# A change to a kernel

A Trainium2 kernel in raw Bass. Each change is traced through the code before it is run; then its result is given, and at the end why.

## The inputs

From the reference program:

~~~python
D_MODEL = 1024
BATCH = 1
SEQ = 512
DEPTH = 1
GRID_W = 64
MIX_WIDTH = D_MODEL
NA_HEADS = 8
NA_WIDTH = MIX_WIDTH // 2
NA_HEAD_DIM = NA_WIDTH // NA_HEADS
NA_WIN_ROWS = 8
NA_WIN_COLS = 16
HG_HEADS = 4
HG_WIDTH = MIX_WIDTH // 4
HG_VAL_DIM = HG_WIDTH // HG_HEADS
HG_KEY_DIM = 64
HG_KWIDTH = HG_HEADS * HG_KEY_DIM
HG_CHUNK = 64
MEM_TOKENS = 256
MEM_HEADS = 4
MEM_WIDTH = MIX_WIDTH // 4
MEM_HEAD_DIM = MEM_WIDTH // MEM_HEADS
IN_SPLITS = (NA_WIDTH, NA_WIDTH, NA_WIDTH,
             HG_KWIDTH, HG_KWIDTH, HG_KWIDTH,
             HG_WIDTH, HG_WIDTH,
             MEM_WIDTH)
IN_WIDTH = sum(IN_SPLITS)
PEER_HEADS = 8
PEER_NKEYS = 128
PEER_TOPK = 16
PEER_QDIM = 256
N_EXPERTS = PEER_NKEYS * PEER_NKEYS
PEER_BLOCK = 128
RMS_EPS = 1e-6
kernel_name = 'hybrid_natten_hgrn2_memxattn_peer_encoder'
_drawn_inputs = setup_inputs
def setup_inputs(seed: int = 0) -> dict:
    key = jax.random.key(seed)
    ks = jax.random.split(key, 16)
    nrm = lambda k, shape, scale: jax.random.normal(k, shape, jnp.float32) * scale
    return {
        'x': nrm(ks[0], (BATCH, SEQ, D_MODEL), 1.0),
        'mem': nrm(ks[1], (BATCH, MEM_TOKENS, D_MODEL), 1.0),
        'attn_norm_g': 1.0 + nrm(ks[2], (DEPTH, D_MODEL), 0.02),
        'w_in': nrm(ks[3], (DEPTH, D_MODEL, IN_WIDTH), D_MODEL ** -0.5),
        'na_rpb': nrm(ks[4], (DEPTH, NA_HEADS, 2 * NA_WIN_ROWS - 1, 2 * NA_WIN_COLS - 1), 0.1),
        'hg_lower_bound': nrm(ks[5], (2, DEPTH + 1, HG_KWIDTH), 0.1),
        'hg_out_norm_g': 1.0 + nrm(ks[6], (DEPTH, HG_WIDTH), 0.02),
        'mem_norm_g': 1.0 + nrm(ks[7], (DEPTH, D_MODEL), 0.02),
        'w_mem_kv': nrm(ks[8], (DEPTH, D_MODEL, 2 * MEM_WIDTH), D_MODEL ** -0.5),
        'w_out': nrm(ks[9], (DEPTH, MIX_WIDTH, D_MODEL), MIX_WIDTH ** -0.5),
        'ffn_norm_g': 1.0 + nrm(ks[10], (DEPTH, D_MODEL), 0.02),
        'peer_w_query': nrm(ks[11], (DEPTH, D_MODEL, PEER_HEADS * PEER_QDIM), D_MODEL ** -0.5),
        'peer_sub_keys': nrm(ks[12], (DEPTH, PEER_HEADS, 2, PEER_NKEYS, PEER_QDIM // 2), (PEER_QDIM // 2) ** -0.5),
        'peer_u': nrm(ks[13], (DEPTH, N_EXPERTS, D_MODEL), D_MODEL ** -0.5),
        'peer_v': nrm(ks[14], (DEPTH, N_EXPERTS, D_MODEL), 0.5),
        'final_norm_g': 1.0 + nrm(ks[15], (D_MODEL,), 0.02),
    }
def setup_inputs(seed=0):
    import zlib
    import numpy as np
    out = dict(_drawn_inputs(seed))
    spreads = {}
    factors = {'hg_out_norm_g': 13.135,
     'mem_norm_g': 5.814,
     'final_norm_g': 8.187,
     'na_rpb': 6.743,
     'ffn_norm_g': 3.519}
    for name, (base, spread) in spreads.items():
        noise = np.random.default_rng([zlib.crc32(name.encode()), seed]).standard_normal(out[name].shape)
        drawn = base * np.exp(spread * noise) if base else spread * noise
        out[name] = __import__('jax').numpy.asarray(drawn.astype(out[name].dtype))
    for name, factor in factors.items():
        out[name] = (out[name] * factor).astype(out[name].dtype)
    return out
~~~

## The kernel

This version passes the check below. Parts that the changes do not touch are left out, as marked.

~~~python
from contextlib import ExitStack
import numpy as np
import concourse.bass as bass
from concourse import mybir
F32 = mybir.dt.float32
F32R = mybir.dt.float32r
U32 = mybir.dt.uint32
ALU = mybir.AluOpType
ACT = mybir.ActivationFunctionType
AX = mybir.AxisListType
P = 128
T, D, MEM = 512, 1024, 256
NT, KD, MT = T // P, D // P, MEM // P
EPS = 1e-6
GRID_W = 64
ROWS = T // GRID_W
NA_HEADS, MEM_HEADS, HG_HEADS, HD = 8, 4, 4, 64
WIN = 16
MAXK = 3 * P
RING_SLOTS = 4
FILL_FIRST = 3
SCALE = float(HD) ** -0.5
CT_NAQ, CT_NAK, CT_NAV, CT_HGQ, CT_FF, CT_FB, CT_I, CT_G, CT_MQ = 0, 4, 8, 12, 14, 16, 18, 20, 22
LEVELS = 7
HPS = 2
PH, NKEYS, TOPK = 8, 128, 16
NEG = -3.0e38
# ... lines 28 to 37 stand in the diff
class Tally:
    def __init__(self, sem):
        self.sem, self.n = sem, 0
    def inc(self, ins):
        ins.then_inc(self.sem, 1)
        self.n += 1
        return self.n
def key_tiles(g):
# ... lines 46 to 83 left out
        kind, a, b, _ = job
# ... lines 85 to 107 left out
def build_mix(nc, dram, keep, psum):
# ... lines 109 to 113 left out
    HALVES = 3
# ... lines 115 to 117 left out
    with ExitStack() as ctx:
        def sb(name, shape, dt=F32):
            return ctx.enter_context(nc.sbuf_tensor(name, shape, dt))
        def sem(name):
            return ctx.enter_context(nc.semaphore(name))
# ... lines 123 to 131 left out
        w_hi = sb("w_hi1", [P, HALVES, KD // 2, P], F32R)
        w_lo = sb("w_lo1", [P, HALVES, KD // 2, P], F32R)
# ... lines 134 to 143 left out
        ss = sb("ss", [P, NT + MT])
# ... lines 145 to 172 left out
        s_sq, s_std, s_rstd, s_xn = sem("sumsq"), sem("std"), sem("rstd"), sem("xn_ready")
# ... lines 174 to 179 left out
        s_diag, s_osq, s_sil, s_fin = sem("diag"), sem("osq"), sem("sil"), sem("hg_fin")
        ev = {"act": act_ev, "dve": dve_ev}
        s_hhi, s_whi, s_wlo, s_half = sem("h_hi_r"), sem("w_hi_r"), sem("w_lo_r"), sem("half_used")
# ... lines 183 to 657 left out
def build_attention(nc, dram, keep, psum):
    PAIRS_NA, PAIRS = NA_HEADS // 2, (NA_HEADS + MEM_HEADS) // 2
    UNITS = PAIRS * 2 * NT
    NA_UNITS = PAIRS_NA * 2 * NT
    S_SLOTS, T_SLOTS, T_LAG, V_LAG = 5, 4, 4, 6
    with ExitStack() as ctx:
        def sb(name, shape, dt=F32):
            return ctx.enter_context(nc.sbuf_tensor(name, shape, dt))
        def sem(name):
            return ctx.enter_context(nc.semaphore(name))
        ident, x_sb, hg_out = keep["ident"], keep["x"], keep["hg_out"]
        h2hi, h2lo = keep["h2hi"], keep["h2lo"]
# ... lines 670 to 680 left out
        w_out = sb("w_out", [P, KD, D])
        h2 = keep["ring"][:, 0:NT * D].rearrange("p (n d) -> p n d", n=NT)
        ss = sb("ss2", [P, NT])
# ... lines 684 to 688 left out
        s_in, s_wo, s_u0 = sem("gain_in"), sem("wout_in"), sem("u_first_in")
        s_score, s_scaled, s_max, s_exp, s_inv, s_prob = (sem("score"), sem("scaled"), sem("nmax_ready"),
                                                          sem("exp_done"), sem("inv_ready"), sem("prob_ready"))
        s_turned, s_probT, s_pv, s_out, s_bm = (sem("turned"), sem("probT_ready"), sem("pv"), sem("mix_ready"),
                                                sem("bm_ready"))
        s_proj, s_x2, s_sq, s_std, s_rstd, s_h2 = (sem("proj"), sem("x2"), sem("sumsq2"), sem("std2_r"),
# ... lines 695 to 700 left out
        def width(u):
            return P * len(unit(u)[3])
        def rows(side):
            return slice(side * HD, side * HD + HD)
        @block.sync
        def _(sp):
            sp.dma_start(wmask[:], dram["window_masks"]).then_inc(s_mask, 16)
            sp.dma_start(x_sb[:], dram["x"].rearrange("(n p) d -> p n d", p=P)).then_inc(s_x, 16)
# ... lines 709 to 715 stand in the diff
                              ALU.add).then_inc(s_bm, 1)
        @block.gpsimd
        def _(pool):
            pool.wait_ge(s_bm, 1)
            masked_bias(pool, 1)
            for h in range(2, NA_HEADS):
                pool.wait_ge(s_scaled, NT * (h - 1))
                masked_bias(pool, h)
        def turned_h2(i, k):
            return psum[:, 4 + 2 * (i % 2) + k // 4, (k % 4) * P:(k % 4 + 1) * P]
        def h2_parts(eng, i):
            for k in range(KD):
                if k % 4 == 0 and eng is nc.scalar:
                    eng.wait_ge(s_hT, 2 * i + k // 4 + 1)
                src, c = turned_h2(i, k), slice(i * P, (i + 1) * P)
                if eng is nc.scalar:
                    eng.activation(h2hi[:, k, c], src, ACT.Identity, scale=gain[:, k:k + 1]).then_inc(s_hi, 1)
                else:
                    eng.wait_ge(s_hi, i * KD + (k // 4 + 1) * 4)
                    eng.scalar_tensor_tensor(h2lo[:, k, c], src, gain[:, k:k + 1], h2hi[:, k, c].bitcast(F32),
                                             ALU.mult, ALU.subtract).then_inc(s_lo, 1)
        @block.scalar
        def _(act):
            def exps(u):
                w = width(u)
                act.wait_ge(s_max, u + 1)
                act.activation(prob[:, u % S_SLOTS, 0:w], prob[:, u % S_SLOTS, 0:w], ACT.Exp, bias=nmax[:, u:u + 1],
                               accum_out=total[:, u:u + 1]).then_inc(s_exp, 1)
# ... lines 744 to 771 left out
        def _(dve):
# ... lines 773 to 775 left out
            def scaled_max(u):
# ... lines 777 to 781 left out
                dst = prob[:, u % S_SLOTS, 0:w]
# ... lines 783 to 832 left out
        def _(pe):
# ... lines 834 to 843 left out
            def turn(u):
# ... lines 845 to 850 left out
            def values(u):
# ... lines 852 to 883 left out
            for n in range(2 * NT):
                i, half = n // 2, slice((n % 2) * BANK, (n % 2) * BANK + BANK)
# ... lines 886 to 895 left out
def build_routing(nc, dram, keep, psum):
    HC = 2 * PH
    WSLOTS, SSLOTS = 3, 4
    with ExitStack() as ctx:
        def sb(name, shape, dt=F32):
            return ctx.enter_context(nc.sbuf_tensor(name, shape, dt))
        def sem(name):
            return ctx.enter_context(nc.semaphore(name))
        ident, chosen, acts = keep["ident"], keep["chosen"], keep["acts"]
        h2hi, h2lo, iota = keep["h2hi"], keep["h2lo"], keep["iota"]
        u_raw, u_hi, u_lo, gel = keep["u_raw"], keep["u_hi"], keep["u_lo"], keep["gel"]
        w_raw = sb("wq_raw", [P, WSLOTS, KD, P])
        w_hi = sb("wq_hi", [P, 2, KD, P], F32R)
        w_lo = sb("wq_lo", [P, 2, KD, P], F32R)
# ... lines 910 to 913 left out
        top_i = sb("top_i", [P, HC, NT, TOPK], U32)
# ... lines 915 to 917 left out
        place = sb("place", [P, PH, NT, TOPK], U32)
        place_ab = sb("place_ab", [P, 2, 2, NT, TOPK], U32)
# ... lines 920 to 926 left out
        s_whi, s_wlo = sem("wq_hi_r"), sem("wq_lo_r")
        s_u = [sem(f"u3_in{i}") for i in range(USLOTS)]
        s_uhi, s_ulo, s_act, s_gel = sem("u3_hi_r"), sem("u3_lo_r"), sem("act3_pe"), sem("gel3_r")
        s_ast = [sem("acts3_out0"), sem("acts3_out1")]
        s_q, s_qsb, s_s, s_ssb = sem("query_pe"), sem("query_sb"), sem("scores_pe"), sem("scores_sb")
        s_top, s_ab, s_eq, s_pick, s_red, s_cast = (sem("top_steps"), sem("ab_ready"), sem("eq_ready"),
                                                    sem("pick_ready"), sem("picked"), sem("top_cast"))
        s_gin, s_gexp, s_g, s_turn, s_out = (sem("gate_in"), sem("gate_exp"), sem("gate_steps"), sem("chosen_pe"),
                                             sem("chosen_sb"))
        block = ctx.enter_context(nc.Block())
        @block.sync
        def _(sp):
            for n in range(EARLY_ROUTING + 4):
                if n < HC:
                    if n >= WSLOTS:
                        sp.wait_ge(s_wlo, n - WSLOTS + 1)
# ... lines 943 to 949 stand in the diff
                    sp.dma_start(acts[m], gel[:, m % 2, :]).then_inc(s_ast[m % 2], 16)
            for i in range(2):
                sp.wait_ge(s_ast[i], 16 * (EARLY_ROUTING // 2))
            for i in range(USLOTS):
                sp.wait_ge(s_u[i], 16 * (EARLY_ROUTING // USLOTS))
        @block.scalar
        def _(act):
            def split_w(n):
# ... lines 958 to 960 left out
                act.copy(w_hi[:, n % 2, :, :], w_raw[:, n % WSLOTS, :, :]).then_inc(s_whi, 1)
            def split_u(n):
                if n >= USLOTS:
                    act.wait_ge(s_u[n % USLOTS], 16 * (n // USLOTS))
                if n >= 2:
                    act.wait_ge(s_act, n - 1)
                act.copy(u_hi[:, n % 2, :, :], u_raw[:, n % USLOTS, :, :]).then_inc(s_uhi, 1)
            act.dma_start(keysT[:], dram["sub_keys"]).then_inc(s_in, 16)
            act.dma_start(iota[:], dram["iota"]).then_inc(s_in, 16)
            split_u(0)
            split_u(1)
            split_w(0)
            split_w(1)
            for n in range(EARLY_ROUTING + 1):
                if n == EARLY_ROUTING:
# ... lines 976 to 1001 left out
        def key_numbers(eng, h):
            for c in range(2):
                dst = pick[:, h % 2, c, :, :].rearrange("p n (s a) -> p n s a", a=TOPK)
# ... lines 1005 to 1008 left out
        def rest_u(eng, n):
            if n >= 2:
                eng.wait_ge(s_act, n - 1)
            eng.wait_ge(s_uhi, n + 1)
            if n == 2:
                eng.wait_ge(s_ulo, 2)
            eng.tensor_tensor(u_lo[:, n % 2, :, :], u_raw[:, n % USLOTS, :, :], u_hi[:, n % 2, :, :].bitcast(F32),
                              ALU.subtract).then_inc(s_ulo, 1)
# ... lines 1017 to 1035 left out
        def _(dve):
# ... lines 1037 to 1064 left out
            for n in range(HC):
# ... lines 1066 to 1070 left out
                if n % 2:
# ... lines 1072 to 1087 left out
                    for c in range(2):
                        dst = pick[:, h % 2, c, :, :].rearrange("p n (s a) -> p n s a", a=TOPK)
# ... lines 1090 to 1106 left out
        def _(pe):
            for n in range(EARLY_ROUTING):
# ... lines 1109 to 1116 left out
                if n < HC:
                    pe.wait_ge(s_wlo, n + 1)
                    if n >= 2:
                        pe.wait_ge(s_qsb, n - 1)
                    for k in range(KD):
                        for a, b in ((w_hi, h2hi), (w_hi, h2lo), (w_lo, h2hi)):
                            last = pe.matmul(psum[:, n % 2, :], a[:, n % 2, k, :], b[:, k, :],
                                             start=(k == 0 and a is w_hi and b is h2hi), stop=(k == KD - 1 and a is w_lo))
                    last.then_inc(s_q, 1)
                if 1 <= n <= HC:
# ... lines 1127 to 1131 left out
                    for t in range(NT):
                        last = pe.matmul(psum[:, 2 + m % 2, t * P:(t + 1) * P], query[:, m % 2, t * P:(t + 1) * P],
# ... lines 1134 to 1136 left out
            for j in range(3):
                if j == 2:
                    pe.wait_ge(s_g, 3)
                for t in range(NT):
                    last = pe.transpose(psum[:, CHOSEN_BANKS[j], t * P:(t + 1) * P],
                                        found[:, j, t, :, :].rearrange("p h s -> p (h s)"), ident[:])
                last.then_inc(s_turn, 1)
def build_gates(nc, dram, keep, psum):
# ... lines 1145 to 1153 stand in the diff
        def sem(name):
# ... lines 1155 to 1160 stand in the diff
        s_hot_i, s_gated, s_hot_j = sem("hot_i_r"), sem("gated_r"), sem("hot_j_r")
        s_prod, s_moved = sem("gate_prod"), sem("gate_moved")
        s_st = keep["gates_out"]
# ... lines 1164 to 1169 stand in the diff
                eng.wait_ge(s, value)
        def over_chunks(eng, body):
            body(0)
            with eng.Fori(1, ITERS) as it:
# ... lines 1174 to 1206 stand in the diff
                                      ALU.is_equal).then_inc(ready, 1)
            def rest_u(turn, e):
                m = turn * USLOTS + e
                dve.wait_ge(s_act, m - 1)
# ... lines 1211 to 1226 stand in the diff
                for b in range(BATCHES):
# ... lines 1228 to 1234 stand in the diff
            def activations(turn, e):
                m = turn * USLOTS + e
                wait(pe, s_ulo, m - 1)
                wait(pe, s_gel, m - 1)
                for k in range(KD):
                    for a, b in ((u_hi, h2hi), (u_hi, h2lo), (u_lo, h2hi)):
                        last = pe.matmul(psum[:, 6 + e % 2, :], a[:, e % 2, k, :], b[:, k, :],
                                         start=(k == 0 and a is u_hi and b is h2hi), stop=(k == KD - 1 and a is u_lo))
                last.then_inc(s_act, 1)
            def body(it):
                for b in range(BATCHES):
                    batch = it * BATCHES + b
                    if b % 2 == 0:
                        activations(it, b // 2)
                    pe.wait_ge(s_gated, batch + 1)
                    pe.wait_ge(s_hot_j, batch + 1)
                    for q in range(QUADS):
                        wait(pe, s_moved, (batch - 1) * QUADS + q + 1)
                        for s in range(4):
                            last = pe.matmul(psum[:, q, s * P:(s + 1) * P], hot_j[:, b % 2, q * 4 + s, :],
# ... lines 1255 to 1260 stand in the diff
                m = turn * USLOTS + e
# ... lines 1262 to 1267 stand in the diff
                wait(act, s_ast[e % 2], (turn * (USLOTS // 2) + e // 2) * 16)
                act.activation(gel[:, e % 2, :], psum[:, 6 + e % 2, :], ACT.Gelu).then_inc(s_gel, 1)
            def body(it):
# ... lines 1271 to 1282 stand in the diff
                        act.wait_ge(s_prod, batch * QUADS + q + 1)
                        start = (b % HALF) * BATCH + q * 4
                        act.copy(chunk[:, half, :, start:start + 4],
                                 psum[:, q, :].rearrange("p (s i) -> p i s", s=4)).then_inc(s_moved, 1)
                    if b % HALF == HALF - 1:
                        act.wait_ge(s_moved, (batch + 1) * QUADS)
# ... lines 1289 to 1422 stand in the diff
                act.activation(std[:, i:i + 1], ss[:, i:i + 1], ACT.Sqrt, bias=eps[:, 0:1], scale=1.0 / D).then_inc(s_std, 1)
# ... lines 1424 to 1512 stand in the diff
    for lv in range(LEVELS):
        h = 64 >> lv
        out[:, lv] = (s // (2 * h) == t // (2 * h)) & (s // h != t // h)
    out[:, LEVELS] = s == t
    return out
def _window_masks():
    out = np.full((P, NT, 3, P), MASKED, np.float32)
    q = np.arange(P)
# ... lines 1521 to 1533 left out
def _columns(g):
    return g.reshape(-1, P).T
def build(nc, dram):
    gates = nc.dram_tensor("gates", [T // CHUNK, NKEYS, NKEYS, CHUNK], F32).ap()
    acts = nc.dram_tensor("acts", [EARLY, NKEYS, T], F32).ap()
    with ExitStack() as ctx:
        def sb(where, name, shape, dt=F32, side=None):
            return where.enter_context(nc.sbuf_tensor(name, shape, dt, side=side))
        psum = ctx.enter_context(nc.psum_tensor("psum", [P, BANKS, BANK], F32))
        keep = {"gates": gates, "acts": acts, "ident": sb(ctx, "ident", [P, P])}
        keep["gates_out"] = [ctx.enter_context(nc.semaphore(f"gates_out{i}")) for i in range(2)]
# ... lines 1545 to 1555 left out
            keep["h2hi"] = sb(ctx, "h2hi", [P, KD, T], F32R, side="right")
            keep["h2lo"] = sb(ctx, "h2lo", [P, KD, T], F32R, side="right")
            keep["u_raw"] = sb(ctx, "u_raw", [P, USLOTS, KD, P], side="right")
            build_attention(nc, dram, keep, psum)
        keep["iota"] = sb(ctx, "iota", [P, P])
        keep["u_hi"] = sb(ctx, "u_hi", [P, 2, KD, P], F32R)
        keep["u_lo"] = sb(ctx, "u_lo", [P, 2, KD, P], F32R)
        keep["gel"] = sb(ctx, "gel", [P, 2, T])
        with ExitStack() as routed:
            keep["chosen"] = sb(routed, "chosen", [P, 3, T])
# ... lines 1566 to 1568 left out
def kernel(x, mem, attn_norm_g, w_in, na_rpb, hg_lower_bound, hg_out_norm_g, mem_norm_g, w_mem_kv, w_out,
# ... lines 1570 to 1592 left out
    dram = {k[3:]: nc.dram_tensor(k, v.shape, F32, kind="ExternalInput").ap() for k, v in arrays.items()}
    dram["out"] = nc.dram_tensor("out", (T, D), F32, kind="ExternalOutput").ap()
# ... lines 1595 to 1597 left out
~~~

## The check

Each version is built for the chip and then run in the instruction-level simulator with its race detector on. The run must end, and the outputs must be finite and agree with the reference within bounds. A version can fail by a data race, a semaphore race, a deadlock, NaN or inf, wrong values, a read of memory that it has not written, or a refusal by the build. The simulator fills memory that was never written with NaN and refuses most reads of bytes that still belong to an earlier tile.

## Change 1, to the kernel above

~~~diff
--- before.py
+++ after.py
@@ -28,10 +28,11 @@
 MASKED = -1.0e30
 BANKS = 8
 BANK = 512
-EARLY_ROUTING, EARLY_GATES = 24, 16
-EARLY = EARLY_ROUTING + EARLY_GATES
-GROUP = 4
+EARLY_ROUTING = 32
+EARLY = NKEYS
 USLOTS = 4
+GATHERED = P
+DENSE = T - GATHERED
 CHUNK = 64
 CHOSEN_BANKS = (4, 5, 0)
 PICK_LAG = 6
@@ -709,7 +710,7 @@
             sp.dma_start(gain[:], dram["ffn_norm_g"]).then_inc(s_in, 16)
             sp.dma_start(w_out[:], dram["w_out"].rearrange("(k p) n -> p k n", p=P)).then_inc(s_wo, 16)
             for n in range(USLOTS):
-                sp.dma_start(keep["u_raw"][:, n, :, :], dram["peer_u"][2 * GROUP + n]).then_inc(s_u0, 16)
+                sp.dma_start(keep["u_raw"][:, n, :, :], dram["peer_u"][n]).then_inc(s_u0, 16)
             sp.wait_ge(s_u0, 16 * USLOTS)
         def masked_bias(eng, h):
             eng.tensor_tensor(bm[:, h % 2, :, :], wmask[:], bias[:, h, :].unsqueeze(1).to_broadcast([P, NT, MAXK]),
@@ -943,7 +944,7 @@
                     sp.dma_start(w_raw[:, n % WSLOTS, :, :], dram["w_query"][n]).then_inc(s_w[n % WSLOTS], 16)
                 if USLOTS <= n < EARLY_ROUTING + USLOTS:
                     sp.wait_ge(s_ulo, n - USLOTS + 1)
-                    sp.dma_start(u_raw[:, n % USLOTS, :, :], dram["peer_u"][2 * GROUP + n]).then_inc(s_u[n % USLOTS], 16)
+                    sp.dma_start(u_raw[:, n % USLOTS, :, :], dram["peer_u"][n]).then_inc(s_u[n % USLOTS], 16)
                 if n >= 4:
                     m = n - 4
                     sp.wait_ge(s_gel, m + 1)
@@ -1145,9 +1146,10 @@
     BATCH, BATCHES = 16, 2 * CHUNK // 16
     QUADS = BATCH // 4
     HALF = BATCHES // 2
-    ITERS = T // (2 * CHUNK)
+    ITERS = DENSE // (2 * CHUNK)
     PER = BATCHES // 2
-    assert EARLY_GATES == PER * ITERS and PER == USLOTS
+    TURNS = (NKEYS - EARLY_ROUTING) // USLOTS
+    assert PER == USLOTS and TURNS > ITERS + 1
     with ExitStack() as ctx:
         def sb(name, shape, dt=F32):
             return ctx.enter_context(nc.sbuf_tensor(name, shape, dt))
@@ -1155,6 +1157,7 @@
             return ctx.enter_context(nc.semaphore(name))
         chosen, gates, acts, h2hi, h2lo = keep["chosen"], keep["gates"], keep["acts"], keep["h2hi"], keep["h2lo"]
         iota, u_raw, u_hi, u_lo, gel = keep["iota"], keep["u_raw"], keep["u_hi"], keep["u_lo"], keep["gel"]
+        keep["picked"] = nc.dram_tensor("picked", [P, 3, GATHERED], F32).ap()
         hot_j = sb("hot_j", [P, 2, BATCH, P])
         hot_i = sb("hot_i", [P, 2, BATCH, P])
         chunk = sb("chunk", [P, 2, P, CHUNK])
@@ -1164,6 +1167,7 @@
         s_u = [sem(f"u4_in{i}") for i in range(USLOTS)]
         s_uhi, s_ulo, s_act, s_gel = sem("u4_hi_r"), sem("u4_lo_r"), sem("act4_pe"), sem("gel4_r")
         s_ast = [sem("acts4_out0"), sem("acts4_out1")]
+        s_picked = sem("picked_out")
         block = ctx.enter_context(nc.Block())
         def wait(eng, s, value):
             if not (isinstance(value, int) and value <= 0):
@@ -1174,33 +1178,36 @@
                 body(it)
         @block.sync
         def _(sp):
-            def load(turn, e, source):
+            def load(turn, e):
                 m = turn * USLOTS + e
                 sp.wait_ge(s_act, m - USLOTS + 1)
-                sp.dma_start(u_raw[:, e, :, :],
-                             dram["peer_u"][bass.ds(source, 1), :, :, :].rearrange("a p k j -> p (a k) j")).then_inc(s_u[e], 16)
+                sp.dma_start(u_raw[:, e, :, :], dram["peer_u"][bass.ds(EARLY_ROUTING + m, 1), :, :, :]
+                             .rearrange("a p k j -> p (a k) j")).then_inc(s_u[e], 16)
             def store(turn, e):
                 m = turn * USLOTS + e
                 sp.wait_ge(s_gel, m + 1)
                 sp.dma_start(acts[bass.ds(EARLY_ROUTING + m, 1), :, :].rearrange("a j t -> j (a t)"),
                              gel[:, e % 2, :]).then_inc(s_ast[e % 2], 16)
-            with sp.Fori(0, ITERS - 1) as it:
+            sp.dma_start(keep["picked"], chosen[:, :, 0:GATHERED]).then_inc(s_picked, 16)
+            with sp.Fori(0, TURNS - 1) as it:
                 for e in range(PER):
-                    load(it + 1, e, 2 * GROUP + EARLY_ROUTING + (it + 1) * USLOTS + e)
+                    load(it + 1, e)
                     store(it, e)
             for e in range(PER):
-                load(ITERS, e, e)
-                store(ITERS - 1, e)
+                store(TURNS - 1, e)
+            sp.wait_ge(s_picked, 16)
+            for s in s_st:
+                sp.wait_ge(s, 16 * ITERS)
             for i in range(2):
-                sp.wait_ge(s_ast[i], 16 * (EARLY_GATES // 2))
+                sp.wait_ge(s_ast[i], 16 * (TURNS * USLOTS // 2))
             for i in range(USLOTS):
-                sp.wait_ge(s_u[i], 16 * ITERS)
+                sp.wait_ge(s_u[i], 16 * (TURNS - 1))
         @block.vector
         def _(dve):
             def one_hots(eng_it, b):
                 batch = eng_it * BATCHES + b
                 wait(dve, s_prod, (batch - 1) * QUADS)
-                tokens = bass.ds(batch * BATCH, BATCH)
+                tokens = bass.ds(batch * BATCH + GATHERED, BATCH)
                 for hot, row, ready in ((hot_i, 0, s_hot_i), (hot_j, 1, s_hot_j)):
                     dve.tensor_tensor(hot[:, b % 2, :, :], iota[:].unsqueeze(1).to_broadcast([P, BATCH, P]),
                                       chosen[:, row, tokens].unsqueeze(2).to_broadcast([P, BATCH, P]),
@@ -1211,16 +1218,22 @@
                 dve.wait_ge(s_uhi, m - 1)
                 dve.tensor_tensor(u_lo[:, e % 2, :, :], u_raw[:, e % USLOTS, :, :], u_hi[:, e % 2, :, :].bitcast(F32),
                                   ALU.subtract).then_inc(s_ulo, 1)
+            def rest_ahead(it, e):
+                if e + 2 < PER:
+                    rest_u(it, e + 2)
+                else:
+                    rest_u(it + 1, e + 2 - PER)
             def body(it):
                 for b in range(BATCHES):
                     one_hots(it, b)
                     if b % 2:
-                        e = b // 2 + 2
-                        if e < PER:
-                            rest_u(it, e)
-                        else:
-                            rest_u(it + 1, e - PER)
+                        rest_ahead(it, b // 2)
             over_chunks(dve, body)
+            with dve.Fori(ITERS, TURNS - 1) as it:
+                for e in range(PER):
+                    rest_ahead(it, e)
+            for e in range(2, PER):
+                rest_u(TURNS - 1, e)
         @block.gpsimd
         def _(pool):
             with pool.Fori(0, ITERS) as it:
@@ -1228,7 +1241,7 @@
                     batch = it * BATCHES + b
                     pool.wait_ge(s_hot_i, batch + 1)
                     pool.tensor_tensor(hot_i[:, b % 2, :, :], hot_i[:, b % 2, :, :],
-                                       chosen[:, 2, bass.ds(batch * BATCH, BATCH)].unsqueeze(2).to_broadcast([P, BATCH, P]),
+                                       chosen[:, 2, bass.ds(batch * BATCH + GATHERED, BATCH)].unsqueeze(2).to_broadcast([P, BATCH, P]),
                                        ALU.mult).then_inc(s_gated, 1)
         @block.tensor
         def _(pe):
@@ -1255,6 +1268,9 @@
                                              hot_i[:, b % 2, q * 4 + s, :], start=True, stop=True)
                         last.then_inc(s_prod, 1)
             over_chunks(pe, body)
+            with pe.Fori(ITERS, TURNS) as it:
+                for e in range(PER):
+                    activations(it, e)
         @block.scalar
         def _(act):
             def split_u(turn, e):
@@ -1262,6 +1278,11 @@
                 wait(act, s_u[e], 16 * turn)
                 act.wait_ge(s_act, m - 1)
                 act.copy(u_hi[:, e % 2, :, :], u_raw[:, e, :, :]).then_inc(s_uhi, 1)
+            def split_ahead(it, e):
+                if e + 2 < PER:
+                    split_u(it, e + 2)
+                else:
+                    split_u(it + 1, e + 2 - PER)
             def gelu(turn, e):
                 m = turn * USLOTS + e
                 act.wait_ge(s_act, m + 1)
@@ -1271,12 +1292,8 @@
                 for b in range(BATCHES):
                     batch, half = it * BATCHES + b, b // HALF
                     if b % 2 == 0:
-                        e = b // 2
-                        gelu(it, e)
-                        if e + 2 < PER:
-                            split_u(it, e + 2)
-                        else:
-                            split_u(it + 1, e + 2 - PER)
+                        gelu(it, b // 2)
+                        split_ahead(it, b // 2)
                     if b % HALF == 0:
                         wait(act, s_st[half], it * 16)
                     for q in range(QUADS):
@@ -1289,134 +1306,123 @@
                         act.dma_start(gates[bass.ds(it * 2 + half, 1), :, :, :].rearrange("c j i t -> j (c i) t"),
                                       chunk[:, half, :, :]).then_inc(s_st[half], 16)
             over_chunks(act, body)
+            with act.Fori(ITERS, TURNS - 1) as it:
+                for e in range(PER):
+                    gelu(it, e)
+                    split_ahead(it, e)
+            for e in range(PER):
+                gelu(TURNS - 1, e)
+                if e + 2 < PER:
+                    split_u(TURNS - 1, e + 2)
 def build_experts(nc, dram, keep, psum):
-    TILES, E = NKEYS, GROUP
-    GROUPS = TILES // E
-    PAIRS, EARLY_PAIRS = GROUPS // 2, EARLY // (2 * E)
-    UR, VR, GR, SR = USLOTS, 2, 4, 4
+    E = USLOTS
+    ROUNDS = NKEYS // E
+    MT_DENSE, SPOTS = 2 * (DENSE // P), 2 * (DENSE // P)
+    QUADS, COLS = GATHERED // 4, 32
+    OPEN = ROUNDS // 2
+    PER = QUADS // (ROUNDS - OPEN)
+    VG = 8
+    assert PER == 2 and SPOTS + 2 <= BANKS
     with ExitStack() as ctx:
         def sb(name, shape, dt=F32):
             return ctx.enter_context(nc.sbuf_tensor(name, shape, dt))
         def sem(name):
             return ctx.enter_context(nc.semaphore(name))
-        x_sb, h2hi, h2lo, gates, acts = keep["x"], keep["h2hi"], keep["h2lo"], keep["gates"], keep["acts"]
-        s_gates = keep["gates_out"]
-        u_raw, u_hi, u_lo, gel = keep["u_raw"], keep["u_hi"], keep["u_lo"], keep["gel"]
+        x_sb, gates, acts, iota = keep["x"], keep["gates"], keep["acts"], keep["iota"]
+        v_raw = keep["u_raw"][:].rearrange("p s k j -> p s (k j)")
+        v_hi = keep["h2hi"][:].rearrange("p (s k) t -> p s (k t)", s=E)
+        v_lo = keep["h2lo"][:].rearrange("p (s k) t -> p s (k t)", s=E)
         eps = sb("eps4", [P, 1])
-        v_raw = sb("v_raw", [P, VR, D])
-        g_sb = sb("g_sb", [P, GR, T])
-        v_hi = sb("v_hi", [P, 2 * E, D], F32R)
-        v_lo = sb("v_lo", [P, 2 * E, D], F32R)
-        wgt = sb("wgt", [P, 2, T])
-        w_hi = sb("w_hi", [P, 2 * E, T], F32R)
-        w_lo = sb("w_lo", [P, 2 * E, T], F32R)
-        fgain = v_raw[:, 0, :]
+        act_in = sb("act_in", [P, E, DENSE])
+        g_in = sb("g_in", [P, E, DENSE])
+        wgt = sb("wgt", [P, 2, DENSE])
+        w_hi = sb("w_hi", [P, E, DENSE], F32R)
+        w_lo = sb("w_lo", [P, E, DENSE], F32R)
+        picked = sb("picked_sb", [P, 3, GATHERED])
+        flat = sb("flat", [P, 2, GATHERED])
+        row_i = sb("row_i", [P, GATHERED], U32)
+        spot_i = sb("spot_i", [P, GATHERED], U32)
+        spot = sb("spot", [P, GATHERED])
+        coef = sb("coef", [P, 4, QUADS * COLS])
+        window = sb("window", [P, 2, 4, COLS])
+        rows = sb("rows", [P, VG, D])
+        fgain = sb("fgain", [P, D])
+        junk = sb("junk", [P, D])
         ss = sb("ss4", [P, NT])
         std = sb("std4", [P, NT])
         rstd = sb("rstd4", [P, NT])
-        s_u = [sem(f"u_in{i}") for i in range(UR)]
-        s_v = [sem(f"v_in{i}") for i in range(VR)]
-        s_g = [sem(f"g_in{i}") for i in range(GR)]
-        s_uhi, s_ulo, s_vhi, s_vlo = sem("u_hi_r"), sem("u_lo_r"), sem("v_hi_r"), sem("v_lo_r")
-        s_act, s_gel, s_wgt, s_whi, s_wlo = sem("act_pe"), sem("gel_r"), sem("wgt_r"), sem("w_hi_r"), sem("w_lo_r")
-        s_outp, s_acc = sem("out_pe"), sem("acc_r")
-        s_fg, s_sq, s_std, s_rstd, s_fin, s_store = (sem("fgain_in"), sem("sumsq4"), sem("std4_r"), sem("rstd4_r"),
-                                                     sem("final_r"), sem("stored"))
+        s_v = [sem(f"v_in{i}") for i in range(E)]
+        s_a = [sem(f"act_in{i}") for i in range(E)]
+        s_g = [sem(f"g_in{i}") for i in range(E)]
+        s_rows = [sem(f"rows_in{i}") for i in range(VG)]
+        s_vhi, s_vlo, s_wgt, s_whi, s_wlo = sem("v_hi_r"), sem("v_lo_r"), sem("wgt_r"), sem("w_hi_r"), sem("w_lo_r")
+        s_out, s_quad = sem("out_pe"), sem("quad_pe")
+        s_picked, s_flat, s_index, s_spot, s_coef, s_window = (sem("picked_in"), sem("flat_r"), sem("index_r"),
+                                                               sem("spot_in"), sem("coef_r"), sem("window_r"))
+        s_acc, s_fg, s_sq, s_std, s_rstd, s_fin, s_store = (sem("acc_r"), sem("fgain_in"), sem("sumsq4"), sem("std4_r"),
+                                                            sem("rstd4_r"), sem("final_r"), sem("stored"))
         block = ctx.enter_context(nc.Block())
         def wait(eng, s, value):
             if not (isinstance(value, int) and value <= 0):
                 eng.wait_ge(s, value)
-        def over_pairs(eng, body):
+        def over_rounds(eng, body):
             body(0, "first")
-            with eng.Fori(1, 1 + EARLY_PAIRS) as it:
-                body(it * 2, "early")
-            body((1 + EARLY_PAIRS) * 2, "again")
-            with eng.Fori(2 + EARLY_PAIRS, PAIRS - 1) as it:
-                body(it * 2, "own")
-            body((PAIRS - 1) * 2, "last")
-        def own(g, e, kind):
-            return g * E + e - (0 if kind == "first" else EARLY)
+            with eng.Fori(1, OPEN) as it:
+                body(it, "plain")
+            body(OPEN, "open")
+            with eng.Fori(OPEN + 1, ROUNDS - 1) as it:
+                body(it, "both")
+            body(ROUNDS - 1, "last")
+        def quads_of(it, kind):
+            return [] if kind in ("first", "plain") else [((it - OPEN) * PER + z, z) for z in range(PER)]
         @block.sync
         def _(sp):
-            def load_u(g, e, kind):
-                n = g * E + e
-                tile = bass.ds(n, 1)
-                wait(sp, s_wgt, n - UR + 1)
-                if kind == "early":
-                    sp.dma_start(u_raw[:, e % UR, 0:T // P, :],
-                                 acts[bass.ds(n - 2 * E, 1), :, :].rearrange("a j (b c) -> j (a b) c", c=P)).then_inc(s_u[e % UR], 16)
-                else:
-                    sp.dma_start(u_raw[:, e % UR, :, :],
-                                 dram["peer_u"][tile, :, :, :].rearrange("a p k j -> p (a k) j")).then_inc(s_u[e % UR], 16)
-            def load_g(g, e):
-                n = g * E + e
-                wait(sp, s_wgt, n - GR + 1)
-                sp.dma_start(g_sb[:, e % GR, :].rearrange("p (c t) -> p c t", t=CHUNK),
-                             gates[:, :, bass.ds(n, 1), :].rearrange("c j a t -> j c (a t)")).then_inc(s_g[e % GR], 16)
-            def loads(g, kind):
-                if kind == "first":
-                    for s in s_gates:
-                        sp.wait_ge(s, 16 * (T // (2 * CHUNK)))
-                for e in range(2 * E):
-                    if not (kind == "first" and e < UR):
-                        load_u(g, e, kind)
-                    load_g(g, e)
-            over_pairs(sp, loads)
-            sp.wait_ge(s_vlo, TILES)
-            sp.dma_start(fgain, dram["final_norm_g"].to_broadcast([P, D])).then_inc(s_fg, 16)
+            sp.dma_start(picked[:], keep["picked"]).then_inc(s_picked, 16)
+            def loads(it, kind):
+                for e in range(E):
+                    n = it * E + e
+                    wait(sp, s_wgt, n - E + 1)
+                    sp.dma_start(act_in[:, e, :], acts[bass.ds(n, 1), :, GATHERED:T].rearrange("a j t -> j (a t)")).then_inc(s_a[e], 16)
+                    sp.dma_start(g_in[:, e, :].rearrange("p (c t) -> p c t", t=CHUNK),
+                                 gates[0:DENSE // CHUNK, :, bass.ds(n, 1), :].rearrange("c j a t -> j c (a t)")).then_inc(s_g[e], 16)
+                    wait(sp, s_vlo, n - E + 1)
+                    sp.dma_start(v_raw[:, e, :], dram["peer_v"][bass.ds(n, 1), :, :].rearrange("a j d -> j (a d)")).then_inc(s_v[e], 16)
+            over_rounds(sp, loads)
+            sp.dma_start(fgain[:], dram["final_norm_g"].to_broadcast([P, D])).then_inc(s_fg, 16)
             for i in range(NT):
                 sp.wait_ge(s_fin, 2 * i + 2)
                 sp.dma_start(dram["out"][i * P:(i + 1) * P, :], x_sb[:, i, :]).then_inc(s_store, 16)
             sp.wait_ge(s_store, 16 * NT)
         @block.gpsimd
         def _(pool):
-            for n in range(VR):
-                pool.dma_start(v_raw[:, n, :], dram["peer_v"][n]).then_inc(s_v[n], 16)
-            with pool.Fori(1, TILES // VR) as it:
-                for e in range(VR):
-                    n = it * VR + e
-                    pool.wait_ge(s_vlo, n - VR + 1)
-                    pool.dma_start(v_raw[:, e, :], dram["peer_v"][bass.ds(n, 1), :, :].rearrange("a j d -> j (a d)")).then_inc(s_v[e], 16)
-        def arrived(eng, sems, g, e, slots):
-            eng.wait_ge(sems[e % slots], (g * (E // slots) + e // slots + 1) * 16)
-        def look_ahead(split, g, e, kind):
-            if e < 2 * E - 2:
-                split(g, e + 2, kind)
-            elif kind in ("again", "own"):
-                split(g + 2, e + 2 - 2 * E, kind)
+            pool.memset(coef[:], 0.0).then_inc(s_coef, 1)
+            values = dram["peer_v"].rearrange("i j d -> (i j) d")
+            spots = acts.rearrange("i j (t a) -> (i j t) a", a=1)
+            pool.wait_ge(s_index, 2)
+            for t in range(GATHERED):
+                pool.indirect_dma_start(spot[:, t:t + 1], None, spots,
+                                        bass.IndirectOffsetOnAxis(ap=spot_i[:, t:t + 1], axis=0)).then_inc(s_spot, 16)
+            for q in range(QUADS):
+                for j in range(4):
+                    t, slot = j * QUADS + q, (q % 2) * 4 + j
+                    if q >= 2:
+                        pool.wait_ge(s_quad, q - 1)
+                    pool.indirect_dma_start(rows[:, slot, :], None, values,
+                                            bass.IndirectOffsetOnAxis(ap=row_i[:, t:t + 1], axis=0)).then_inc(s_rows[slot], 16)
         @block.scalar
         def _(act):
-            def split_u(g, e, kind):
-                wait(act, s_u[e % UR], (g * (E // UR) + e // UR) * 16)
-                wait(act, s_act, own(g, e, kind) - 1)
-                act.copy(u_hi[:, e % 2, :, :], u_raw[:, e % UR, :, :]).then_inc(s_uhi, 1)
-            def activate(g, e, kind):
-                act.wait_ge(s_act, own(g, e, kind) + 1)
-                look_ahead(split_u, g, e, kind)
-                wait(act, s_wgt, g * E + e - 1)
-                act.activation(gel[:, e % 2, :], psum[:, e % SR, :], ACT.Gelu).then_inc(s_gel, 1)
-            def body(g, kind):
-                if kind == "again":
-                    split_u(g, 0, kind)
-                    split_u(g, 1, kind)
-                if kind == "first":
-                    activate(g, 0, kind)
-                    activate(g, 1, kind)
-                for half in range(2):
-                    for e in range(half * E, half * E + E):
-                        n = g * E + e
-                        if kind != "early" and not (kind == "first" and e < 2):
-                            activate(g, e, kind)
-                        act.wait_ge(s_wgt, n + 1)
-                        wait(act, s_outp, (g + half - 1) * 8)
-                        act.copy(w_hi[:, e, :], wgt[:, e % 2, :]).then_inc(s_whi, 1)
-                    for e in range(half * E, half * E + E):
-                        arrived(act, s_v, g, e, VR)
-                        act.copy(v_hi[:, e, :], v_raw[:, e % VR, :]).then_inc(s_vhi, 1)
-            over_pairs(act, body)
+            def body(it, kind):
+                for e in range(E):
+                    n = it * E + e
+                    act.wait_ge(s_v[e], (it + 1) * 16)
+                    wait(act, s_out, n - E + 1)
+                    act.copy(v_hi[:, e, :], v_raw[:, e, :]).then_inc(s_vhi, 1)
+                    act.wait_ge(s_wgt, n + 1)
+                    act.copy(w_hi[:, e, :], wgt[:, e % 2, :]).then_inc(s_whi, 1)
+            over_rounds(act, body)
             for i in range(NT):
-                act.wait_ge(s_acc, GROUPS * 8 - (8 - 2 * (i + 1)))
-                act.activation(gel[:].rearrange("p a t -> p (a t)"), x_sb[:, i, :], ACT.Square, accum_out=ss[:, i:i + 1]).then_inc(s_sq, 1)
+                act.wait_ge(s_acc, 2 * i + 2)
+                act.activation(junk[:], x_sb[:, i, :], ACT.Square, accum_out=ss[:, i:i + 1]).then_inc(s_sq, 1)
                 act.wait_ge(s_sq, i + 1)
                 if i == 0:
                     act.wait_ge(s_rstd, 1)
@@ -1424,89 +1430,83 @@
         @block.vector
         def _(dve):
             dve.memset(eps[:], EPS).then_inc(s_rstd, 1)
-            def rest_u(g, e, kind):
-                dve.wait_ge(s_uhi, own(g, e, kind) - 1)
-                dve.tensor_tensor(u_lo[:, e % 2, :, :], u_raw[:, e % UR, :, :], u_hi[:, e % 2, :, :].bitcast(F32),
-                                  ALU.subtract).then_inc(s_ulo, 1)
-            def rest_v(g, e):
-                dve.wait_ge(s_vhi, g * E + e + 1)
-                dve.tensor_tensor(v_lo[:, e, :], v_raw[:, e % VR, :], v_hi[:, e, :].bitcast(F32), ALU.subtract).then_inc(s_vlo, 1)
-            def accumulate(g, m):
-                dve.wait_ge(s_outp, g * 8 + m + 1)
-                dst = x_sb[:, m // 2, (m % 2) * BANK:(m % 2 + 1) * BANK]
-                dve.tensor_tensor(dst, psum[:, SR + m % 4, :], dst, ALU.add).then_inc(s_acc, 1)
-            def body(g, kind):
-                if kind == "again":
-                    rest_u(g, 0, kind)
-                    rest_u(g, 1, kind)
-                if kind == "first":
-                    look_ahead(rest_u, g, 0, kind)
-                    look_ahead(rest_u, g, 1, kind)
-                for half in range(2):
-                    for e in range(half * E, half * E + E):
-                        n = g * E + e
-                        if kind == "early":
-                            dve.wait_ge(s_u[e % UR], (g * (E // UR) + e // UR) * 16)
-                            activated = u_raw[:, e % UR, 0:T // P, :].rearrange("p a b -> p (a b)")
-                        else:
-                            if not (kind == "first" and e < 2):
-                                look_ahead(rest_u, g, e, kind)
-                            dve.wait_ge(s_gel, own(g, e, kind) + 1)
-                            activated = gel[:, e % 2, :]
-                        arrived(dve, s_g, g, e, GR)
-                        wait(dve, s_wlo, n - 1)
-                        dve.tensor_tensor(wgt[:, e % 2, :], activated, g_sb[:, e % GR, :], ALU.mult).then_inc(s_wgt, 1)
-                        dve.wait_ge(s_whi, n + 1)
-                        dve.tensor_tensor(w_lo[:, e, :], wgt[:, e % 2, :], w_hi[:, e, :].bitcast(F32), ALU.subtract).then_inc(s_wlo, 1)
-                    for m in range(8):
-                        if not (kind == "first" and half == 0):
-                            accumulate(g + half - 1, m)
-                        if m % 2 == 0:
-                            rest_v(g, half * E + m // 2)
-            over_pairs(dve, body)
-            for m in range(8):
-                accumulate(GROUPS - 1, m)
+            dve.wait_ge(s_picked, 16)
+            dve.scalar_tensor_tensor(flat[:, 0, :], picked[:, 0, :], float(NKEYS), picked[:, 1, :], ALU.mult, ALU.add).then_inc(s_flat, 1)
+            dve.wait_ge(s_flat, 1)
+            dve.tensor_copy(row_i[:], flat[:, 0, :]).then_inc(s_index, 1)
+            dve.scalar_tensor_tensor(flat[:, 1, :], flat[:, 0, :], float(T), iota[:], ALU.mult, ALU.add).then_inc(s_flat, 1)
+            dve.wait_ge(s_flat, 2)
+            dve.tensor_copy(spot_i[:], flat[:, 1, :]).then_inc(s_index, 1)
+            def body(it, kind):
+                if kind == "open":
+                    dve.wait_ge(s_spot, 16 * GATHERED)
+                    dve.wait_ge(s_coef, 1)
+                    dve.tensor_tensor(coef[:, :, COLS - 1::COLS], spot[:].rearrange("p (j q) -> p j q", j=4),
+                                      picked[:, 2, :].rearrange("p (j q) -> p j q", j=4), ALU.mult).then_inc(s_coef, 1)
+                    dve.wait_ge(s_coef, 2)
+                for e in range(E):
+                    n = it * E + e
+                    for q, z in quads_of(it, kind):
+                        if e == 2 * z:
+                            wait(dve, s_quad, q - 1)
+                            dve.tensor_copy(window[:, z, :, :], coef[:, :, bass.ds(q * (COLS - 1) + COLS - 1, COLS)]).then_inc(s_window, 1)
+                    dve.wait_ge(s_a[e], (it + 1) * 16)
+                    dve.wait_ge(s_g[e], (it + 1) * 16)
+                    wait(dve, s_wlo, n - 1)
+                    dve.tensor_tensor(wgt[:, e % 2, :], act_in[:, e, :], g_in[:, e, :], ALU.mult).then_inc(s_wgt, 1)
+                    dve.wait_ge(s_vhi, n + 1)
+                    dve.tensor_tensor(v_lo[:, e, :], v_raw[:, e, :], v_hi[:, e, :].bitcast(F32), ALU.subtract).then_inc(s_vlo, 1)
+                    dve.wait_ge(s_whi, n + 1)
+                    dve.tensor_tensor(w_lo[:, e, :], wgt[:, e % 2, :], w_hi[:, e, :].bitcast(F32), ALU.subtract).then_inc(s_wlo, 1)
+            over_rounds(dve, body)
+            def accumulate(i, half, bank):
+                dst = x_sb[:, i, half * BANK:(half + 1) * BANK]
+                dve.tensor_tensor(dst, psum[:, bank, :], dst, ALU.add).then_inc(s_acc, 1)
+            dve.wait_ge(s_quad, QUADS)
+            for half in range(2):
+                accumulate(0, half, SPOTS + half)
+            dve.wait_ge(s_out, NKEYS)
+            for m in range(SPOTS):
+                accumulate(1 + m // 2, m % 2, m)
             dve.wait_ge(s_fg, 16)
             for i in range(NT):
                 dve.wait_ge(s_std, i + 1)
                 dve.reciprocal(rstd[:, i:i + 1], std[:, i:i + 1]).then_inc(s_rstd, 1)
                 dve.wait_ge(s_rstd, i + 2)
-                dve.wait_ge(s_acc, GROUPS * 8)
+                dve.wait_ge(s_acc, 2 * NT)
                 for half in range(2):
                     c = slice(half * BANK, (half + 1) * BANK)
                     dve.scalar_tensor_tensor(x_sb[:, i, c], x_sb[:, i, c], rstd[:, i:i + 1], fgain[:, c],
                                              ALU.mult, ALU.mult).then_inc(s_fin, 1)
         @block.tensor
         def _(pe):
-            def activations(g, e, kind):
-                wait(pe, s_ulo, own(g, e, kind) - 1)
-                wait(pe, s_gel, own(g, e, kind) - SR + 1)
-                for k in range(KD):
-                    for a, b in ((u_hi, h2hi), (u_hi, h2lo), (u_lo, h2hi)):
-                        last = pe.matmul(psum[:, e % SR, :], a[:, e % 2, k, :], b[:, k, :],
-                                         start=(k == 0 and a is u_hi and b is h2hi), stop=(k == KD - 1 and a is u_lo))
-                last.then_inc(s_act, 1)
-            def outputs(g, half):
-                pe.wait_ge(s_wlo, (g + 1) * E)
-                pe.wait_ge(s_vlo, (g + 1) * E)
-                for m in range(8):
+            def outputs(n, e, kind):
+                pe.wait_ge(s_wlo, n + 1)
+                pe.wait_ge(s_vlo, n + 1)
+                for m in range(SPOTS):
                     t, c = slice((m // 2) * P, (m // 2 + 1) * P), slice((m % 2) * BANK, (m % 2 + 1) * BANK)
-                    wait(pe, s_acc, g * 8 + m - 3)
-                    for e in range(half * E, half * E + E):
-                        for a, b in ((w_hi, v_hi), (w_hi, v_lo), (w_lo, v_hi)):
-                            last = pe.matmul(psum[:, SR + m % 4, :], a[:, e, t], b[:, e, c],
-                                             start=(e == half * E and a is w_hi and b is v_hi),
-                                             stop=(e == half * E + E - 1 and a is w_lo))
-                    last.then_inc(s_outp, 1)
-            def body(g, kind):
+                    for a, b in ((w_hi, v_hi), (w_hi, v_lo), (w_lo, v_hi)):
+                        last = pe.matmul(psum[:, m, :], a[:, e, t], b[:, e, c],
+                                         start=(kind == "first" and e == 0 and a is w_hi and b is v_hi),
+                                         stop=(kind == "last" and e == E - 1 and a is w_lo))
+                last.then_inc(s_out, 1)
+            def quad(it, q, z, kind):
+                pe.wait_ge(s_window, q + 1)
+                for j in range(4):
+                    pe.wait_ge(s_rows[z * 4 + j], (it - OPEN + 1) * 16)
                 for half in range(2):
-                    if kind != "early":
-                        for e in range(E):
-                            activations(g, half * E + e, kind)
-                    if not (kind == "first" and half == 0):
-                        outputs(g + half - 1, 1 - half)
-            over_pairs(pe, body)
-            outputs(GROUPS - 1, 1)
+                    c = slice(half * BANK, (half + 1) * BANK)
+                    for j in range(4):
+                        last = pe.matmul(psum[j * COLS:(j + 1) * COLS, SPOTS + half, :], window[:, z, j, :], rows[:, z * 4 + j, c],
+                                         start=(kind == "open" and z == 0), stop=(kind == "last" and z == PER - 1))
+                last.then_inc(s_quad, 1)
+            def body(it, kind):
+                for e in range(E):
+                    outputs(it * E + e, e, kind)
+                    for q, z in quads_of(it, kind):
+                        if e == 2 * z + 1:
+                            quad(it, q, z, kind)
+            over_rounds(pe, body)
 def _level_masks():
     s, t = np.arange(P)[:, None], np.arange(P)[None, :]
     out = np.zeros((P, LEVELS + 1, P), np.float32)
~~~

### Trace

**Step 1, hunks in order.**
1. Constants: EARLY_ROUTING 24→32, EARLY 40→128 (size of DRAM `acts`), GROUP dropped, GATHERED=128, DENSE=384.
2. Attention preload: `peer_u[n]` for n 0..3 instead of `8+n`.
3. Routing load: same index change, n=4..35.
4. Gates constants: ITERS 4→3, TURNS=(128-32)/4=24.
5. Gates: new DRAM `picked` [128,3,128] and semaphore `s_picked`.
6. Gates sync: `load` loses `source`; store loop covers 24 turns; waits on `s_st`, `s_ast`, `s_u` re-counted.
7. Gates vector, gpsimd: token offset +128; `rest_ahead`; extra turns.
8. Gates tensor, scalar: extra `activations`, `gelu`, `split_ahead` turns.
9. Experts rewritten: 384 tokens dense in PSUM banks 0..5, 128 tokens by row gathers in banks 6, 7; v tiles live in `u_raw`, `h2hi`, `h2lo`.

**Step 2, u tiles across blocks.** Routing loads tiles 4..35, eight per slot; its last wait is `16 * (EARLY_ROUTING // USLOTS)` = 128 = 8·16. The loop `range(EARLY_ROUTING + 4)` reaches n=35. Tiles 32..35 are therefore in slots 0..3 when gates begins, and gates turn 0 means tile 32+m. `load(it+1,e)` fetches 32+4(it+1)+e, up to it=22, e=3: tile 127. It waits `s_act` ≥ m-3, that is, activation m-4 done, which needed u_hi and u_lo of that tile; the slot is free. The final `s_u` is 16·23, matching 23 loads. The routing lines that run `split_u` and `rest_u` at the new trip count are left out; the printed PE loop guards its routing work with `n < HC` and `1 <= n <= HC`.

**Step 3, gates trips.** DVE: body turns 0..2 end with `rest_u(3,1)`; the Fori from 3 starts with `rest_u(3,2)` and ends at it=22 with `rest_u(23,1)`; then (23,2) and (23,3). No turn is skipped. Scalar follows the same sequence, with gelu of all four in turn 23. PE runs turns 0..2 in `body`, then 3..23. For m=95 PE waits `s_ulo` ≥ 94; rest indices 2..95 give 94. `gel` waits `s_ast[e%2]` ≥ (2·turn+e//2)·16, exactly the earlier stores of that parity. The total of 48 per parity matches `TURNS * USLOTS // 2`. Could SP and ACT hold each other? SP's `load(it+1,e)` needs activation (it,e), whose splits come two tiles earlier; ACT's gelu needs store m-2, already earlier in SP order. The chain advances.

**Step 4, token offsets.** Batch 23 reads tokens 23·16+128=496..511, in bounds. Chunks 0..5 of `gates` hold tokens 128..511. Experts read `gates[0:6]` and `acts[n,:,128:512]`, the same 384 tokens in order. Each `s_st` gets 3 increments of 16, and SP waits for 48 before the block ends. `picked` is stored from `chosen` and awaited before `chosen` is released.

**Step 5, space and views.** Shared tiles are x 16, u_raw 16, h2hi 16, h2lo 16, u_hi 8, u_lo 8, gel 4 KiB and small ones. The new tiles come to about 88 KiB (rows 32, coef 16), below the removed tiles' roughly 116 KiB. Space shrinks. `h2hi` [P,8,512] splits into 4 slots of 2·512=1024 elements, a whole v row each; h2 has no reader left in this block.

**Step 6, dense ring.** n=0: `wait` skips non-positive values. n=4, slot 0: SP waits `s_wgt`≥1 and `s_vlo`≥1. ACT waits `s_out`≥1 before refilling v_hi slot 0, hence outputs(0) are complete. DVE writes v_lo after `s_vhi`≥5, which follows that wait, and w_lo after `s_whi`≥5. `wgt[:, e%2]` waits `s_wlo`≥n-1, whose w_lo waited for w_hi. PE waits `s_wlo` and `s_vlo` ≥ n+1, covering the hi parts transitively. Start is set only at n=0 per bank and each bank is its own group; the six banks stay open to n=127. The Trainium skill's PSUM page says `first_mm` clears the one bank in the written quadrants, so other banks are untouched.

**Step 7, index arithmetic.** flat = i·128+j ≤ 16383; the second is flat·512 + iota. If iota holds the column number, as its use against `chosen` implies, this is the flat position of acts[i,j,t], at most 8388607. Is that exact? The VectorE page gives exactness below 2^24. `s_flat` waits separate the dependent DVE instructions; pool waits `s_index`≥2. The sources, `(i j) d` and `(i j t) a`, are contiguous whole tensors, with one index per partition.

**Step 8, sliding window.** `coef` positions 31::32 are 32 per j, matching q=0..31, value of token 32j+q at 32q+31. The window starts at 31q+31: its column q is 32q+31, the wanted one. Another nonzero would need a second multiple of 32 in [31q,31q+31], which has 32 values: none. At q=31 the range is 992..1023, in bounds. The memset is ordered by `s_coef`≥1, the scatter by `s_coef`≥2.

**Step 9, quad accumulation.** The output is `psum[32j:32j+32, 6+half, :]`, with partition 32j+q being the token: correct. Start positions 0/32/64/96 are the ones the TensorE page names, and moving width is 512. Start is set at q=0 for each j and half: does one clear another's sum? No; each j is its own quadrant. Later q add zero to the other rows.

**Step 10, gather flow.** Round 16: q=0 uses rows 0..3, q=1 rows 4..7, each awaiting 16. Round 17 awaits 32. Pool at q=2 waits `s_quad`≥1, the last reader of that half. DVE at q=2 waits `s_quad`≥1; PE issued quad 0 at e=1 of round 16, whose window precedes it. Final round 31: q=30, 31; `s_window` reaches 32 and `s_quad` 32. No circular wait appears: pool needs only earlier quads. `s_spot` has one wait, for the full total of 2048.

**Step 11, tail.** DVE reads banks 6, 7 after `s_quad`≥32 and banks 0..5 after `s_out`≥128. `s_acc` rises in order i=0..3, eight in all, and ACT's Square waits 2i+2. DVE rescales x only after `s_std` i+1, behind the Square. `junk` reuse sits behind `s_sq`. `fgain` is its own tile, awaited on `s_fg`.

**Step 12, weighing.** No fault was met in the printed lines. Remaining doubt lies in unseen routing lines under the larger EARLY_ROUTING and in builder treatment of the indirect DMAs and reused names. The riskiest new access is the row gather into `rows`, closed by `pool.wait_ge(s_quad, q - 1)` and PE's per-slot `s_rows` wait. The forecast is that it passes.

Verdict before the run: it passes the check (chance of passing: 77 in 100).

### Result

The version passed the check. It also gave the right result on a Trainium2 chip.

## Why change 1 passed

A near version failed with a data race:

~~~text
RaceCondition: Single-core race (core 0)
WRITE(coef) without proper synchronization with prior op READ(chunk) that updates gates_out0 to 48, but this WRITE only waited on gates_out0 >= 32. The prior op is SDMA packets on HWDGE queue of Activation (qActDynamicHW) engines 0,1,2,3,4,5,6,7,8,9,10,11,12,13,14,15 (#13 on engine 0).
[cut]
~~~

From that version to this one:

~~~diff
--- before.py
+++ after.py
@@ -1197,4 +1197,6 @@
                 store(TURNS - 1, e)
             sp.wait_ge(s_picked, 16)
+            for s in s_st:
+                sp.wait_ge(s, 16 * ITERS)
             for i in range(2):
                 sp.wait_ge(s_ast[i], 16 * (TURNS * USLOTS // 2))
@@ -1328,5 +1330,4 @@
             return ctx.enter_context(nc.semaphore(name))
         x_sb, gates, acts, iota = keep["x"], keep["gates"], keep["acts"], keep["iota"]
-        s_gates = keep["gates_out"]
         v_raw = keep["u_raw"][:].rearrange("p s k j -> p s (k j)")
         v_hi = keep["h2hi"][:].rearrange("p (s k) t -> p s (k t)", s=E)
@@ -1378,6 +1379,4 @@
         def _(sp):
             sp.dma_start(picked[:], keep["picked"]).then_inc(s_picked, 16)
-            for s in s_gates:
-                sp.wait_ge(s, 16 * (DENSE // (2 * CHUNK)))
             def loads(it, kind):
                 for e in range(E):
~~~

The easiest place to break is the handover from `build_gates` to `build_experts`. `chunk` belongs to the gates block, and the message shows `coef` on bytes that `chunk` held. `pool.memset(coef[:], 0.0)` is Pool's first experts instruction and follows no wait in that block.

Each `chunk` half is stored by ACT's DMA in `gates`, three times, with `s_st[half]` rising to 48. Inside the loop ACT waits only `it * 16`, so 32 at `it` = 2. The third store of each half has no later trip to wait for it.

The added `sp.wait_ge(s, 16 * ITERS)` in the gates sync body needs 48 on both semaphores before that block ends, so no experts instruction can touch those bytes early.

The near version waited for 48 too, but on SP inside the experts block, which orders SP's loads of `gates` and does not hold Pool. Its message fits exactly: the write of `coef` had waited for `gates_out0 >= 32`, and the read of `chunk` that brings it to 48 was still open. `gates_out1` is likely alike; the message does not name it.

The deciding rule comes from the code and the message; the DMA page agrees that only the full increment tells that a transfer has finished.

The trace in hindsight. The forecast was right. Step 4 decided it: "SP waits for 48 before the block ends", and 3·16 = 48 recounts. It used that count without saying what it protects: that `coef` or any other experts tile can take the bytes of `chunk`. Step 5 added up space and not reuse, and step 12 ranked the row gather as riskiest.

One item of step 1 is inexact: it lists the gates sync wait on `s_st` as re-counted, while the diff adds it there and drops the like wait on `s_gates` from the experts block. The sums hold: 88 and 116 KiB, 94 rests, windows 992..1023.

Step 2 leaned on left-out `split_u` and `rest_u` trips, and step 7 on iota holding the column number. The pass settles both for the simulator, along with the indirect DMAs and the total of 2048 on `s_spot`.

To carry over. When a block's tiles are freed and the next block allocates over them, check that every DMA still reading the old tiles is awaited to its full count before the first block ends, or that each engine's first write over those bytes follows such a wait; a wait by one engine inside the next block does not by itself hold another engine's first write.
